# A change to a kernel

A Trainium2 kernel in Tile for eight cores. Each change is traced through the code before it is run; then its result is given, and at the end why.

## The inputs

From the reference program:

~~~python
D_MODEL = 1024
BATCH = 1
SEQ = 512
DEPTH = 2
N_A_LAYERS = DEPTH // 2
N_B_LAYERS = DEPTH - N_A_LAYERS
S5_GROUP = 16
S5_GROUPS = D_MODEL // S5_GROUP
S5_STATE = 64
DT_MIN = 1e-3
DT_MAX = 1e-1
LAMBDA_RE_MAX = -1e-4
HEAD_DIM = 64
N_Q_HEADS = D_MODEL // HEAD_DIM
N_KV_HEADS = 4
Q_PER_KV = N_Q_HEADS // N_KV_HEADS
WINDOW = 128
BLOCK = 128
D_FF = 4 * D_MODEL
NORM_EPS = 1e-5
kernel_name = "yoco_s5_swa_sink_hybrid"
_drawn_inputs = setup_float32
def setup_float32(seed: int = 0) -> dict:
    key = jax.random.key(0)
    ks = jax.random.split(key, 26)
    f32 = jnp.float32
    nrm = lambda k, shape, s: jax.random.normal(k, shape, f32) * s
    G, P, GC, D = S5_GROUPS, S5_STATE, S5_GROUP, D_MODEL
    HQ = N_Q_HEADS * HEAD_DIM
    HKV = N_KV_HEADS * HEAD_DIM
    x = jax.random.normal(ks[0], (BATCH, SEQ, D), f32)
    norm_mix = 1.0 + nrm(ks[1], (DEPTH, D), 0.02)
    norm_mlp = 1.0 + nrm(ks[2], (DEPTH, D), 0.02)
    norm_kv = 1.0 + nrm(ks[3], (D,), 0.02)
    norm_final = 1.0 + nrm(ks[4], (D,), 0.02)
    s5_a_re = -0.5 + nrm(ks[5], (N_A_LAYERS, G, P), 0.01)
    s5_a_im = (jnp.pi * jnp.arange(P, dtype=f32))[None, None, :] + nrm(ks[6], (N_A_LAYERS, G, P), 0.01)
    s5_log_dt = jax.random.uniform(ks[7], (N_A_LAYERS, G), f32, math.log(DT_MIN), math.log(DT_MAX))
    s5_b_re = nrm(ks[8], (N_A_LAYERS, G, P, GC), (2.0 * GC) ** -0.5)
    s5_b_im = nrm(ks[9], (N_A_LAYERS, G, P, GC), (2.0 * GC) ** -0.5)
    s5_c_re = nrm(ks[10], (N_A_LAYERS, G, GC, P), P ** -0.5)
    s5_c_im = nrm(ks[11], (N_A_LAYERS, G, GC, P), P ** -0.5)
    s5_d = nrm(ks[12], (N_A_LAYERS, D), 1.0)
    s5_w_glu = nrm(ks[13], (N_A_LAYERS, D, 2 * D), D ** -0.5)
    s5_b_glu = nrm(ks[14], (N_A_LAYERS, 2 * D), 0.01)
    w_kv = nrm(ks[15], (D, 2 * HKV), D ** -0.5)
    b_kv = nrm(ks[16], (2 * HKV,), 0.01)
    w_q = nrm(ks[17], (N_B_LAYERS, D, HQ), D ** -0.5)
    b_q = nrm(ks[18], (N_B_LAYERS, HQ), 0.01)
    sinks = nrm(ks[19], (N_B_LAYERS, N_Q_HEADS), 0.5)
    w_o = nrm(ks[20], (N_B_LAYERS, HQ, D), HQ ** -0.5)
    b_o = nrm(ks[21], (N_B_LAYERS, D), 0.01)
    w_mlp_in = nrm(ks[22], (DEPTH, D, D_FF), D ** -0.5)
    w_mlp_out = nrm(ks[23], (DEPTH, D_FF, D), D_FF ** -0.5)
    return {"x": x, "norm_mix": norm_mix, "norm_mlp": norm_mlp, "norm_kv": norm_kv,
            "norm_final": norm_final, "s5_a_re": s5_a_re, "s5_a_im": s5_a_im,
            "s5_log_dt": s5_log_dt, "s5_b_re": s5_b_re, "s5_b_im": s5_b_im,
            "s5_c_re": s5_c_re, "s5_c_im": s5_c_im, "s5_d": s5_d, "s5_w_glu": s5_w_glu,
            "s5_b_glu": s5_b_glu, "w_kv": w_kv, "b_kv": b_kv, "w_q": w_q, "b_q": b_q,
            "sinks": sinks, "w_o": w_o, "b_o": b_o, "w_mlp_in": w_mlp_in,
            "w_mlp_out": w_mlp_out}
def setup_float32(seed=0):
    import zlib
    import numpy as np
    out = dict(_drawn_inputs(seed))
    spreads = {}
    factors = {'norm_mix': 6.371,
     'norm_kv': 8.0,
     'norm_final': 8.074,
     's5_a_re': 64.0,
     's5_b_glu': 8.0,
     'b_kv': 46.775,
     'b_q': 8.0,
     'sinks': 64.0,
     'b_o': 46.278}
    for name, (base, spread) in spreads.items():
        noise = np.random.default_rng([zlib.crc32(name.encode()), seed]).standard_normal(out[name].shape)
        drawn = base * np.exp(spread * noise) if base else spread * noise
        out[name] = __import__('jax').numpy.asarray(drawn.astype(out[name].dtype))
    for name, factor in factors.items():
        out[name] = (out[name] * factor).astype(out[name].dtype)
    return out
def setup_inputs():
    return {k: jnp.asarray(v).astype(jnp.bfloat16) for k, v in setup_float32(0).items()}
~~~

## The kernel

This version passes the check below.

~~~python
import numpy as np
import ml_dtypes
import concourse.bass as bass
from concourse import mybir
BF = mybir.dt.bfloat16
F32 = mybir.dt.float32
H16 = mybir.dt.float16
ALU = mybir.AluOpType
ACTF = mybir.ActivationFunctionType
AX = mybir.AxisListType
ALL = ("core_a", "core_b", "hbm")
G8 = [list(range(8))]
ENG3 = {mybir.EngineType.PE, mybir.EngineType.DVE, mybir.EngineType.Activation}
MAGIC = 12582912.0
EPS = 1e-5
TWO_PI = 6.2831853
def input_shard_spec():
    return {
        "s5_a_re": (None, ALL, None),
        "s5_a_im": (None, ALL, None),
        "s5_log_dt": (None, ALL),
        "s5_b_re": (None, ALL, None, None),
        "s5_b_im": (None, ALL, None, None),
        "s5_c_re": (None, ALL, None, None),
        "s5_c_im": (None, ALL, None, None),
        "s5_d": (None, ALL),
        "w_mlp_in": (None, None, ALL),
        "w_mlp_out": (None, ALL, None),
    }
def _consts():
    bf = ml_dtypes.bfloat16
    ident = np.eye(128, dtype=np.float32).astype(bf)
    fc = np.zeros((128, 78), np.float32)
    fc[:, 0:9] = np.arange(9)
    fc[:64, 9], fc[64:, 9] = .25, .5
    fc[:64, 10], fc[64:, 10] = .5, .75
    fc[:, 11] = .25
    fc[:64, 12], fc[64:, 12] = 1., -1.
    fc[:, 13] = TWO_PI * fc[:, 12]
    fc[:, 14:78] = np.arange(64)
    i = np.arange(64)[:, None]
    j = np.arange(192)[None, :]
    diff = i + 128 - j
    band = (diff >= 0) & (diff < 128)
    masks = np.zeros((8, 128, 192), np.float32)
    for r in range(8):
        ok = band & (64 * r - 128 + j >= 0)
        m = np.where(ok, 0.0, -1e30)
        masks[r] = np.concatenate([m, m], axis=0)
    return ident, fc, masks.reshape(1024, 192).astype(bf)
def kernel(tc, ins, outs):
    nc = tc.nc
    v_, s_, g_, t_, sy = nc.vector, nc.scalar, nc.gpsimd, nc.tensor, nc.sync
    out = outs[0]
    ident_np, fc_np, mask_np = _consts()
    ident_d = nc.inline_tensor(ident_np, name="c_ident")
    fc_d = nc.inline_tensor(fc_np, name="c_fc")
    mask_d = nc.inline_tensor(mask_np, name="c_mask")
    def bc(ap, axis, n):
        ap = ap.unsqueeze(axis)
        shp = list(ap.shape)
        shp[axis] = n
        return ap.to_broadcast(shp)
    def copyx(eng, o, i):
        if eng is s_:
            s_.copy(o, i)
        else:
            eng.tensor_copy(o, i)
    import contextlib
    with contextlib.ExitStack() as es:
        P = es.enter_context(tc.sbuf_pool(name="main", bufs=1))
        PS = es.enter_context(tc.psum_pool(name="ps", bufs=7))
        PZ = es.enter_context(tc.psum_pool(name="pz", bufs=1))
        def psum(shape, dt=F32, name="ps"):
            return PS.tile(shape, dt, tag="ps", name=name)
        def sb(shape, dt, name, tag=None):
            return P.tile(shape, dt, name=name, tag=tag or name)
        pid_s = sy.partition_id()
        pid_t = t_.partition_id()
        pid_v = v_.partition_id()
        x = ins["x"]
        X1 = sb([128, 4, 1024], BF, "X1", "big")
        ar = sb([16, 128], BF, "ar")
        dr = sb([8, 128], BF, "dr")
        ldt = sb([128, 8], BF, "ldt")
        ident = sb([128, 128], BF, "ident")
        fc = sb([128, 78], F32, "fc")
        Y = sb([128, 2, 8, 16], BF, "Y")
        Cn = sb([128, 2, 2, 64], BF, "Cn")
        sy.dma_start(out=ident[:], in_=ident_d[:, :])
        for i, nm in enumerate(["s5_a_re", "s5_a_im"]):
            sy.dma_start(out=ar[8 * i:8 * i + 8, :].rearrange("g (a p) -> g a p", a=2), in_=bc(ins[nm][0], 1, 2))
        sy.dma_start(out=ldt[:], in_=ins["s5_log_dt"][0].partition_broadcast(128))
        sy.dma_start(out=fc[:], in_=fc_d[:, :])
        xv = x[0].rearrange("(k t u) d -> t k u d", t=2, u=4)
        for i, nm in enumerate(["s5_c_re", "s5_c_im"]):
            sy.dma_start(out=Cn[:, i, :, :], in_=bc(ins[nm][0].rearrange("g c p -> (g c) p"), 1, 2))
        for q in range(2):
            for t2 in range(2):
                sy.dma_start(out=X1[64 * t2:64 * t2 + 64, 2 * q:2 * q + 2, :], in_=xv[t2][:, 2 * q:2 * q + 2, :])
        for i, nm in enumerate(["s5_b_re", "s5_b_im"]):
            for d in range(2):
                g_.dma_start(out=Y[64 * d:64 * d + 64, i, :, :], in_=ins[nm][0].rearrange("g p c -> p g c"))
        sy.dma_start(out=dr[:].rearrange("g (t c) -> g t c", t=8), in_=bc(ins["s5_d"][0].rearrange("(g c) -> g c", c=16), 1, 8))
        gm = sb([128, 128], BF, "gm")
        sy.dma_start(out=gm[:], in_=ins["norm_mix"][0, bass.ds(pid_s * 128, 128)].partition_broadcast(128))
        wglu = sb([128, 8, 2048], BF, "wglu", "W")
        xr = sb([64, 1024], BF, "xr")
        NV = 48
        vec = sb([NV, 128], BF, "vec")
        brow = sb([1, 3600], BF, "brow")
        mask = sb([128, 192], BF, "mask")
        rows = lambda ap: ap.rearrange("(m p) -> m p", p=128)
        small = [
            (xr[:], x[0, bass.ds(pid_s * 64, 64), :]),
            (brow[:, 0:2048], ins["s5_b_glu"][:, :]),
            (vec[8:24, :], ins["norm_mlp"][:, :].rearrange("l (m p) -> (l m) p", p=128)),
            (vec[0:8, :], rows(ins["norm_mix"][1])),
            (vec[24:32, :], rows(ins["norm_kv"][:])),
            (vec[32:40, :], rows(ins["b_o"][0])),
            (vec[40:48, :], rows(ins["norm_final"][:])),
        ]
        late_small = [
            (brow[:, 2048:2560], ins["b_kv"][:].unsqueeze(0)),
            (brow[:, 2560:3584], ins["b_q"][:, :]),
            (brow[:, 3584:3600], ins["sinks"][:, :]),
            (mask[:], mask_d[bass.ds(pid_s * 128, 128), :]),
        ]
        for kc in range(8):
            sy.dma_start(out=wglu[:, kc, :], in_=ins["s5_w_glu"][0, kc * 128:kc * 128 + 128, :])
            if kc < 7:
                sy.dma_start(out=small[kc][0], in_=small[kc][1])
        win, wout = [], []
        def load_in(l, wi, trig=None, qs=(0, 1)):
            for q in qs:
                d = sy.dma_start(out=wi[:, 4 * q:4 * q + 4, :],
                                 in_=ins["w_mlp_in"][l, 512 * q:512 * q + 512, :].rearrange("(a p) f -> p a f", p=128))
                if trig is not None:
                    after(d, trig)
            if qs[0] == 0:
                win.append(wi)
        def load_out(l, wo, trig, qs=(0, 1)):
            for q in qs:
                d = sy.dma_start(out=wo[:, 2 * q:2 * q + 2, :],
                                 in_=ins["w_mlp_out"][l, 256 * q:256 * q + 256, :].rearrange("(a p) f -> p a f", p=128))
                after(d, trig)
            if qs[0] == 0:
                wout.append(wo)
        wkv = sb([128, 8, 512], BF, "wkv")
        wq = sb([128, 8, 1024], BF, "wq")
        W2 = sb([128, 16384], BF, "W2", "W")
        wo_ = W2[:, 0:8192].rearrange("p (a f) -> p a f", a=8)
        def after(dma, trig):
            tc.add_manual_dep(dma.ins, trig.ins.name,
                              mybir.DependencyInfo(mybir.DependencyClass.Sync, mybir.DependencyReason.DATA), reason="pace")
        def load_kv(trig):
            after(sy.dma_start(out=wkv[:], in_=ins["w_kv"][:, :].rearrange("(a p) f -> p a f", p=128)), trig)
        wqr = W2[:, 8192:16384].rearrange("p (a f) -> p a f", a=8)
        def load_q(q, trig):
            after(sy.dma_start(out=wqr[:, 2 * q:2 * q + 2, :],
                               in_=ins["w_q"][0, 256 * q:256 * q + 256, :].rearrange("(a p) f -> p a f", p=128)), trig)
        def load_o(q, trig):
            if True:
                after(sy.dma_start(out=wo_[:, 4 * q:4 * q + 4, :],
                                   in_=ins["w_o"][0, 512 * q:512 * q + 512, :].rearrange("(a p) f -> p a f", p=128)), trig)
        tt = lambda o, a, b, op: v_.tensor_tensor(out=o, in0=a, in1=b, op=op)
        gt = lambda o, a, b, op: g_.tensor_tensor(out=o, in0=a, in1=b, op=op)
        tw = sb([128, 4], F32, "tw")
        preload = lambda i, src, fn: s_.activation(tw[:, i:i + 1], src, fn, scale=0.0)
        ones = sb([128, 128], BF, "ones")
        hones = sb([128, 128], H16, "hones")
        id2 = sb([128, 64], H16, "id2")
        pz = PZ.tile([128, 512], F32, name="pz")
        def warm(n):
            for _ in range(n):
                t_.matmul(pz[:].rearrange("p (a b) -> p a b", a=4), lhsT=ident[:], rhs=bc(ones[:], 1, 4), start=True, stop=True)
        nh = sb([128, 4], F32, "nh")
        qp = sb([128, 1], F32, "qp")
        Az = sb([128, 8, 144], H16, "Az")
        Az2 = sb([128, 8, 128], H16, "Az2")
        Bp = sb([128, 8, 240], H16, "Bp")
        zc = sb([128, 8, 65], H16, "zc")
        zs = sb([128, 8, 65], H16, "zs")
        id16 = sb([128, 128], H16, "id16")
        swp = sb([128, 128], H16, "swp")
        kva = sb([128, 4, 10, 64], H16, "kva")
        s5 = tc.manual_schedule(engines=ENG3 | {mybir.EngineType.Pool})
        s5.__enter__()
        v_.memset(ones[:], 1.0)
        v_.memset(hones[:], 0.0)
        for h in range(2):
            v_.memset(hones[64 * h:64 * h + 64, 64 * h:64 * h + 64], 1.0)
        v_.memset(nh[:], -0.5)
        v_.memset(qp[:], TWO_PI / 4)
        v_.memset(Bp[:, :, 0:112], 0.0)
        v_.memset(Bp[:, :, 128:240], 0.0)
        v_.memset(zc[:, :, 0:1], 0.0)
        r8m = sb([128, 8, 64], F32, "r8m")
        v_.memset(r8m[:, :, 0:1], 0.0)
        v_.memset(zs[:, :, 0:1], 0.0)
        v_.tensor_copy(tw[:, 3:4], ones[:, bass.ds(pid_v, 1)])
        preload(0, ones[:, 0:1], ACTF.Exp)
        hT = sb([128, 8, 64], F32, "hT")
        jv, off, oc = fc[:, 0:9], fc[:, 9:11], fc[:, 11:12]
        sg, sg2, kk = fc[:, 12:13], fc[:, 13:14], fc[:, 14:78]
        dt = sb([128, 8], F32, "dt")
        s_.activation(dt[:], ldt[:], ACTF.Exp)
        pa = psum([128, 16], BF, "pa")
        t_.transpose(pa[:], ar[:], ident[0:16, 0:16])
        v_.tensor_copy(id16[:], ident[:])
        for h in range(2):
            v_.tensor_copy(id2[64 * h:64 * h + 64, :], id16[64 * h:64 * h + 64, 64 * h:64 * h + 64])
        v_.tensor_copy(swp[:, 0:64], id16[:, 64:128])
        v_.tensor_copy(swp[:, 64:128], id16[:, 0:64])
        lre = sb([128, 8], F32, "lre")
        aim = sb([128, 8], F32, "aim")
        dsk = sb([128, 8], F32, "dsk")
        red = sb([128, 8], F32, "red")
        f = sb([128, 8], F32, "f")
        f8 = sb([128, 2, 8], F32, "f8")
        mg = sb([128, 160], F32, "mg")
        an = sb([128, 160], F32, "an")
        rn = sb([128, 160], F32, "rn")
        lgj = lambda t: t[:, 0:144].rearrange("p (l g j) -> p l g j", l=2, g=8)
        jb = bc(bc(jv, 1, 2), 2, 8)
        v_.tensor_scalar(out=lre[:], in0=pa[:, 0:8], scalar1=-1e-4, scalar2=None, op0=ALU.min)
        v_.tensor_copy(aim[:], pa[:, 8:16])
        tt(red[:], lre[:], dt[:], ALU.mult)
        v_.scalar_tensor_tensor(out=f[:], in0=aim[:], scalar=0.15915494309189535, in1=dt[:], op0=ALU.mult, op1=ALU.mult)
        v_.tensor_scalar(out=f8[:, 0], in0=f[:], scalar1=8.0, scalar2=None, op0=ALU.mult)
        v_.tensor_scalar(out=f8[:, 1], in0=f8[:, 0], scalar1=MAGIC, scalar2=MAGIC, op0=ALU.add, op1=ALU.subtract)
        tt(f8[:, 0], f8[:, 0], f8[:, 1], ALU.subtract)
        a2 = sb([128, 8, 64], F32, "a2")
        rc = sb([128, 512], F32, "rc")
        rs_ = sb([128, 512], F32, "rs_")
        a2f = a2[:].rearrange("p g k -> p (g k)")
        gt(a2[:], bc(kk, 1, 8), bc(f8[:, 0], 2, 64), ALU.mult)
        tt(lgj(mg), jb, bc(bc(red[:], 1, 2), 3, 9), ALU.mult)
        v_.tensor_copy(mg[:, 144:160].rearrange("p (a g) -> p a g", a=2), bc(red[:], 1, 2))
        s_.activation(mg[:], mg[:], ACTF.Exp)
        preload(1, mg[:, 0:1], ACTF.Sin)
        ss = sb([128, 4], F32, "ss")
        junk = sb([128, 1024], BF, "junk", "part0")
        def square(u):
            s_.activation(junk[:], X1[:, u, :], ACTF.Square, accum_out=ss[:, u:u + 1])
        tt(lgj(an), jb, bc(bc(f[:], 1, 2), 3, 9), ALU.mult)
        tt(lgj(an), lgj(an), bc(bc(off, 2, 8), 3, 9), ALU.add)
        v_.tensor_scalar(out=an[:, 144:152], in0=f[:], scalar1=0.25, scalar2=None, op0=ALU.add)
        v_.tensor_copy(an[:, 152:160], f[:])
        v_.tensor_scalar(out=rn[:], in0=an[:], scalar1=MAGIC, scalar2=MAGIC, op0=ALU.add, op1=ALU.subtract)
        tt(an[:], an[:], rn[:], ALU.subtract)
        s_.activation(an[:], an[:], ACTF.Sin, scale=TWO_PI)
        ka = sb([128, 6, 8], F32, "ka")
        tt(ka[:, 0], lre[:], lre[:], ALU.mult)
        tt(ka[:, 1], aim[:], aim[:], ALU.mult)
        tt(ka[:, 0], ka[:, 0], ka[:, 1], ALU.add)
        v_.reciprocal(ka[:, 0], ka[:, 0])
        v_.tensor_scalar(out=rs_[:], in0=a2f, scalar1=MAGIC, scalar2=MAGIC, op0=ALU.add, op1=ALU.subtract)
        tt(rs_[:], a2f, rs_[:], ALU.subtract)
        pc = psum([128, 2, 128], BF, "pc")
        for i in range(2):
            t_.transpose(pc[:, i, :], Cn[:, i].rearrange("p a b -> p (a b)"), ident[:])
        pdk = psum([128, 8], BF, "pdk")
        t_.transpose(pdk[:], dr[:], ident[0:8, 0:8])
        CT = sb([128, 2, 8, 16], BF, "CT")
        for u in range(4):
            square(u)
            if u == 0:
                s_.copy(CT[:].rearrange("p a g c -> p a (g c)"), pc[:])
        s_.copy(dsk[:], pdk[:])
        s_.copy(r8m[:, :, 1:64], bc(lgj(mg)[:, 0, :, 8], 2, 63))
        s_.activation(rc[:], rs_[:], ACTF.Abs)
        s_.activation(rs_[:], rs_[:], ACTF.Sin, scale=sg2)
        s_.activation(rc[:], rc[:], ACTF.Sin, scale=-TWO_PI, bias=qp[:])
        L = sb([128, 160], F32, "L")
        tt(L[:], an[:], mg[:], ALU.mult)
        Lv = lgj(L)
        c1, s1 = L[:, 144:152], L[:, 152:160]
        Am = sb([128, 8, 9, 16], H16, "Am")
        At = sb([128, 8, 9, 16], H16, "At")
        stt = v_.scalar_tensor_tensor
        stt(out=ka[:, 1], in0=c1, scalar=-1.0, in1=lre[:], op0=ALU.add, op1=ALU.mult)
        tt(ka[:, 2], s1, aim[:], ALU.mult)
        stt(out=ka[:, 4], in0=c1, scalar=-1.0, in1=aim[:], op0=ALU.add, op1=ALU.mult)
        tt(ka[:, 3], s1, lre[:], ALU.mult)
        tt(ka[:, 1], ka[:, 1], ka[:, 2], ALU.add)
        tt(ka[:, 3], ka[:, 3], ka[:, 4], ALU.subtract)
        stt(out=ka[:, 4], in0=ka[:, 1], scalar=sg, in1=ka[:, 0], op0=ALU.mult, op1=ALU.mult)
        stt(out=ka[:, 5], in0=ka[:, 3], scalar=sg, in1=ka[:, 0], op0=ALU.mult, op1=ALU.mult)
        E = sb([128, 2, 8, 8], F32, "E")
        Et = sb([128, 2, 8, 8], F32, "Et")
        kb = lambda i: bc(bc(ka[:, i], 1, 2), 3, 8)
        Lr = Lv[:, :, :, 7::-1]
        tt(E[:], Lr, kb(4), ALU.mult)
        tt(Et[:], Lr, kb(5), ALU.mult)
        tt(E[:, 0], E[:, 0], Et[:, 1], ALU.add)
        tt(E[:, 1], E[:, 1], Et[:, 0], ALU.subtract)
        VT = sb([128, 8, 8, 16], H16, "VT")
        Vt = sb([128, 8, 8, 16], H16, "Vt", "part3")
        tt(Vt[:], bc(Y[:, 1], 2, 8), bc(E[:, 1], 3, 16), ALU.mult)
        tt(VT[:], bc(Y[:, 0], 2, 8), bc(E[:, 0], 3, 16), ALU.mult)
        tt(VT[:], VT[:], Vt[:], ALU.add)
        v_.tensor_copy(Bp[:, :, 112:128], VT[:, :, 7, :])
        rsx = sb([128, 4], F32, "rsx")
        gt(At[:], bc(CT[:, 1], 2, 9), bc(Lv[:, 1], 3, 16), ALU.mult)
        g_.tensor_scalar(out=ss[:], in0=ss[:], scalar1=1.0 / 1024, scalar2=EPS, op0=ALU.mult, op1=ALU.add)
        gt(rsx[:], ss[:], nh[:], ALU.pow)
        gt(Am[:], bc(CT[:, 0], 2, 9), bc(Lv[:, 0], 3, 16), ALU.mult)
        for i in range(10):
            t_.matmul(pz[:].rearrange("p (a b) -> p a b", a=4), lhsT=CT[:, 0].rearrange("p g c -> p (g c)"), rhs=bc(ones[:], 1, 4), start=True, stop=True)
        pv_ = psum([128, 8, 128], H16, "pv")
        for g in range(8):
            t_.transpose(pv_[:, g, :], VT[:, g].rearrange("p t c -> p (t c)"), id16[:])
        V = sb([128, 8, 128], H16, "V")
        for h in range(2):
            s_.copy(V[:, 4 * h:4 * h + 4], pv_[:, 4 * h:4 * h + 4])
        preload(2, rc[:, 0:1], ACTF.Gelu_apprx_tanh)
        warm(4)
        un = sb([128, 8, 4, 16], H16, "un")
        for u in range(4):
            stt(out=un[:, :, u, :], in0=X1[:, u, bass.ds(pid_v * 128, 128)].rearrange("p (g c) -> p g c", c=16),
                scalar=rsx[:, u:u + 1], in1=gm[:].rearrange("p (g c) -> p g c", c=16), op0=ALU.mult, op1=ALU.mult)
        pu = psum([128, 8, 64], H16, "pu")
        for g in range(8):
            for t2 in range(2):
                h = slice(64 * t2, 64 * t2 + 64)
                t_.transpose(pu[h, g, :], un[h, g].rearrange("p u c -> p (u c)"), id16[h, h])
        U = sb([128, 8, 64], H16, "U")
        tt(Az[:].rearrange("p g (j c) -> p g j c", c=16), Am[:], At[:], ALU.add)
        v_.tensor_copy(U[:], pu[:])
        Ud = sb([128, 8, 64], H16, "Ud")
        gt(Ud[:], U[:], bc(dsk[:], 2, 64), ALU.mult)
        for q in range(2):
            ps2 = psum([128, 4, 128], F32, "ps2")
            t_.matmul(ps2[:], lhsT=swp[:], rhs=Az[:, 4 * q:4 * q + 4, 16:144], start=True, stop=True)
            s_.copy(Az2[:, 4 * q:4 * q + 4, :], ps2[:])
        p1 = psum([128, 8, 64], F32, "p1")
        p2 = psum([128, 8, 64], F32, "p2")
        for g in range(8):
            t_.matmul(p1[:, g, :], lhsT=V[:, g, :], rhs=U[:, g, :], start=True, stop=True)
        for g in range(8):
            t_.matmul(p2[0:64, g, :], lhsT=V[:, g, 64:128], rhs=U[:, g, :], start=True, stop=True)
            t_.matmul(p2[64:128, g, :], lhsT=V[:, g, 0:64], rhs=U[:, g, :], start=True, stop=True)
        w1 = sb([128, 512], H16, "w1")
        w2 = sb([128, 512], H16, "w2")
        rh = sb([128, 2, 512], H16, "rh")
        tt(w1[:], p1[:].rearrange("p g k -> p (g k)"), rc[:], ALU.mult)
        tt(w2[:], p2[:].rearrange("p g k -> p (g k)"), rs_[:], ALU.mult)
        tt(w1[:], w1[:], w2[:], ALU.add)
        s_.copy(rh[:, 0], rc[:])
        s_.copy(rh[:, 1], rs_[:])
        z = sb([128, 512], H16, "z")
        v_.tensor_tensor_scan(out=z[:], data0=r8m[:].rearrange("p g k -> p (g k)"), data1=w1[:], initial=0.0,
                              op0=ALU.mult, op1=ALU.add)
        tt(zc[:, :, 1:65], z[:].rearrange("p (g k) -> p g k", g=8), rh[:, 0].rearrange("p (g k) -> p g k", g=8), ALU.mult)
        tt(zs[:, :, 1:65], z[:].rearrange("p (g k) -> p g k", g=8), rh[:, 1].rearrange("p (g k) -> p g k", g=8), ALU.mult)
        MT = sb([128, 8, 128], H16, "MT")
        for q in range(2):
            pm = psum([128, 4, 128], F32, "pm")
            for g4 in range(4):
                g = 4 * q + g4
                for tp in range(8):
                    t_.matmul(pm[:, g4, 16 * tp:128], lhsT=Bp[:, g, 112 - 16 * tp:240 - 16 * tp],
                              rhs=Az[:, g, 0:128 - 16 * tp], start=(tp == 0), stop=(tp == 7), skip_group_check=True)
            s_.copy(MT[:, 4 * q:4 * q + 4, :], pm[:])
        py = psum([128, 4, 128], F32, "py")
        terms = [(lambda g: U[:, g, :], lambda g: MT[:, g, :]), (lambda g: Ud[:, g, :], lambda g: id16[:]),
                 (lambda g: zc[:, g, 0:64], lambda g: Az[:, g, 16:144]), (lambda g: zs[:, g, 0:64], lambda g: Az2[:, g])]
        for i, (lt, rt_) in enumerate(terms):
            for g4 in range(4):
                for gh in range(2):
                    g = gh * 4 + g4
                    t_.matmul(py[64 * gh:64 * gh + 64, g4, :], lhsT=lt(g), rhs=rt_(g), start=(i == 0 and g4 == 0), stop=(i == 3),
                              skip_group_check=True)
        yg = sb([128, 8, 4, 16], H16, "yg")
        s_.activation(yg[:].rearrange("p t g c -> p g t c"), py[:].rearrange("p g (t c) -> p g t c", c=16), ACTF.Gelu_apprx_tanh)
        ysb = sb([128, 8, 64], H16, "ysb")
        yv = ysb[:].rearrange("p s (k t) -> p t (s k)", t=8)
        for b in range(2):
            pt = psum([128, 4, 64], H16, f"pt{b}")
            for t in range(4 * b, 4 * b + 4):
                for gh in range(2):
                    h = slice(64 * gh, 64 * gh + 64)
                    t_.transpose(pt[h, t - 4 * b, :], yg[h, t].rearrange("p g c -> p (g c)"), id16[h, h])
            copyx(s_ if b == 0 else v_, yv[:, 4 * b:4 * b + 4, :], pt[:])
        px = psum([128, 8, 64], BF, "px")
        for m in range(8):
            t_.transpose(px[:, m, :], xr[:, 128 * m:128 * m + 128], ident[0:64, 0:64])
        s_.copy(hT[:], px[:])
        pvec = psum([128, NV], BF, "pvec")
        t_.transpose(pvec[:], vec[0:NV, :], ident[0:NV, 0:NV])
        vc = sb([128, NV], F32, "vc")
        s_.copy(vc[:], pvec[:])
        gmix1, gmlp, gkv, bo, gfin = vc[:, 0:8], [vc[:, 8:16], vc[:, 16:24]], vc[:, 24:32], vc[:, 32:40], vc[:, 40:48]
        s5.__exit__(None, None, None)
        ya = sb([128, 8, 64], H16, "ya")
        with tc.collective(replica_groups=G8, shared_outs=[ya[:]], sems=1) as cc:
            n = cc.remote_dma_broadcast_einops(ya[:], ysb[:], remote_sem=cc.sems[0], rearrange="R p S f -> S p R f")
            trig = cc.last_trigger
            cc.wait_inc(cc.sems[0], n, acquire=[ya[:]])
        for _ in range(5):
            t_.matmul(pz[:], lhsT=id16[:], rhs=ysb[:].rearrange("p a b -> p (a b)"), start=True, stop=True)
        load_in(0, sb([128, 8, 512], BF, "win0"), trig)
        for o, i in late_small:
            after(sy.dma_start(out=o, in_=i), trig)
        sqs = sb([128, 8, 64], BF, "sqs")
        class Stats:
            def __init__(self):
                self.ps = psum([128, 64], F32, "pms")
            def piece(self, m0, m1):
                self.square(m0, m1)
                self.sum(m0, m1)
            def square(self, m0, m1):
                s_.activation(sqs[:, m0:m1], hT[:, m0:m1], ACTF.Square)
            def sum(self, m0, m1):
                for m in range(m0, m1):
                    t_.matmul(self.ps[:], lhsT=ones[:], rhs=sqs[:, m, :], start=(m == 0), stop=(m == 7))
            def done(self):
                ms = P.tile([128, 64], F32, name="ms", tag="ms", bufs=2)
                v_.tensor_scalar(out=ms[:], in0=self.ps[:], scalar1=1.0 / 1024, scalar2=EPS, op0=ALU.mult, op1=ALU.add)
                return ms
        def mlp(l, produce, post, loads=None, late=None, more=lambda i: None, perm=lambda kc: None):
            hg = P.tile([128, 4, 2, 64], H16, name=f"hg{l}", tag="hg")
            ag = [P.tile([128, 8, 2, 64], H16, name=f"ag{l}{q}", tag=f"ag{q}") for q in range(4)]
            with tc.collective(replica_groups=G8, shared_outs=[a[:] for a in ag], sems=4) as cc:
                for q in range(4):
                    produce(q)
                    tt(hg[:, q], hT[:, 2 * q:2 * q + 2, :], bc(gmlp[l][:, 2 * q:2 * q + 2], 2, 64), ALU.mult)
                    n = cc.remote_dma_broadcast_einops(ag[q][:], hg[:, q], remote_sem=cc.sems[q], repeat="R p k f -> S p R k f")
                    cc.wait_inc(cc.sems[q], n, acquire=[ag[q][:]])
                trig = cc.last_trigger
            if loads:
                loads(trig)
            st = Stats()
            for q in range(4):
                st.square(2 * q, 2 * q + 2)
            if l == 0:
                preload(3, sqs[:, 7, 0:1], ACTF.Sqrt)
            act = [P.tile([128, 512], BF, name=f"act{l}{m}", tag=f"act{m}") for m in range(4)]
            pu_ = [psum([128, 512], F32, f"up{l}{m}") for m in range(4)]
            for q in range(4):
                order = [(k, m) for k in range(2) for m in range(4)] if q < 3 else [(k, m) for m in range(4) for k in range(2)]
                for k, m in order:
                    t_.matmul(pu_[m][:].rearrange("p (r t) -> p r t", r=8), lhsT=win[l][:, 2 * q + k, 128 * m:128 * m + 128],
                              rhs=ag[q][:, :, k, :], start=(q == 0 and k == 0), stop=(q == 3 and k == 1))
            st.sum(0, 8)
            ms = st.done()
            rms = sb([128, 64], F32, f"rms{l}")
            for m in range(4):
                rl = P.tile([128, 512], H16, name="rl", tag="rl", bufs=2)
                s_.activation(rl[:], pu_[m][:], ACTF.Relu)
                tt(act[m][:], rl[:], rl[:], ALU.mult)
            v_.reciprocal(rms[:], ms[:])
            blocks = ((0, 3), (3, 5), (5, 7), (7, 8))
            part = [P.tile([128, b1 - b0, 512], BF, name=f"part{l}{b0}", tag=f"part{b0}") for b0, b1 in blocks]
            red_ = [P.tile([128, 8, b1 - b0, 64], BF, name=f"red{l}{b0}", tag=f"red{b0}") for b0, b1 in blocks]
            with tc.collective(replica_groups=G8, shared_outs=[r[:] for r in red_], sems=4) as cc:
                for n2, (b0, b1) in enumerate(blocks):
                    for n in range(b0, b1):
                        for c0, c1 in ((0, 512),) if n < 7 else ((0, 256), (256, 512)):
                            pd = psum([128, c1 - c0], F32, "pd")
                            for m in range(4):
                                t_.matmul(pd[:], lhsT=wout[l][:, m, 128 * n:128 * n + 128], rhs=act[m][:, c0:c1], start=(m == 0), stop=(m == 3))
                            copyx(s_ if n % 2 and c1 != 256 else v_, part[n2][:, n - b0, c0:c1], pd[:])
                        perm(n)
                    k = cc.remote_dma_broadcast_einops(red_[n2][:], part[n2][:], remote_sem=cc.sems[n2],
                                                       rearrange="R p n (S t) -> S p R n t")
                    cc.wait_inc(cc.sems[n2], k, acquire=[red_[n2][:]])
                trig = cc.last_trigger
            if late:
                late(trig)
            psm = {}
            def total(*pieces):
                m0, m1 = blocks[pieces[0]][0], blocks[pieces[-1]][1]
                psm[m0] = psum([128, m1 - m0, 64], F32, "psm")
                for n2 in pieces:
                    b0, b1 = blocks[n2]
                    for r in range(8):
                        t_.matmul(psm[m0][:, b0 - m0:b1 - m0], lhsT=ident[:], rhs=red_[n2][:, r], start=(r == 0), stop=(r == 7))
            def apply(m0, m1):
                tm = P.tile([128, m1 - m0, 64], F32, name="tm", tag="tm", bufs=2)
                tt(tm[:], psm[m0][:], bc(rms[:], 1, m1 - m0), ALU.mult)
                tt(hT[:, m0:m1, :], hT[:, m0:m1, :], tm[:], ALU.add)
                post[0](m0, m1)
            with tc.manual_schedule(engines=ENG3):
                total(0, 1)
                total(2)
                apply(0, 5)
                post[1](0, 5)
                apply(5, 7)
                total(3)
                more(0)
                apply(7, 8)
                post[1](5, 7)
                more(1)
                post[1](7, 8)
        th = sb([128, 8, 64], F32, "th")
        def glu(q):
            sl = slice(2 * q, 2 * q + 2)
            pgat = psum([128, 2, 64], F32, "pgat")
            pval = psum([128, 2, 64], F32, "pval")
            for pp, off in ((pgat, 1024), (pval, 0)):
                for i in range(2):
                    c = off + 128 * (2 * q + i)
                    t_.matmul(pp[:, i, :], lhsT=brow[0:1, c:c + 128], rhs=ones[0:1, 0:64], start=(i == 0), stop=False, skip_group_check=True)
                for i in range(2):
                    c = off + 128 * (2 * q + i)
                    for kc in range(8):
                        t_.matmul(pp[:, i, :], lhsT=wglu[:, kc, c:c + 128], rhs=ya[:, kc, :],
                                  start=False, stop=(kc == 7), skip_group_check=True)
            s_.activation(th[:, sl], pgat[:], ACTF.Tanh, scale=0.5)
            v_.scalar_tensor_tensor(out=th[:, sl], in0=th[:, sl], scalar=1.0, in1=pval[:], op0=ALU.add, op1=ALU.mult)
            v_.scalar_tensor_tensor(out=hT[:, sl], in0=th[:, sl], scalar=0.5, in1=hT[:, sl], op0=ALU.mult, op1=ALU.add)
        hk = sb([128, 8, 64], H16, "hk")
        hq = sb([128, 8, 64], H16, "hq")
        at = {}
        def kv_scale(m0, m1):
            tt(hk[:, m0:m1], hT[:, m0:m1], bc(gkv[:, m0:m1], 2, 64), ALU.mult)
            if m0 == 0:
                at["st"] = Stats()
                at["pk"] = psum([128, 4, 64], F32, "pk")
            at["st"].square(m0, m1)
        def kv_mm(m0, m1):
            pk = at["pk"]
            for kc in range(m0, m1):
                for m in range(4):
                    t_.matmul(pk[:, m, :], lhsT=wkv[:, kc, 128 * m:128 * m + 128], rhs=hk[:, kc, :],
                              start=(m == 0 and kc == 0), stop=False, skip_group_check=True)
            at["st"].sum(m0, m1)
        def q_hn(m0, m1):
            sl = slice(m0, m1)
            tt(hq[:, sl], hT[:, sl], bc(gmix1[:, sl], 2, 64), ALU.mult)
        def q_kc(kc):
            if kc == 0:
                at["pq"] = psum([128, 2, 4, 64], F32, "pq")
            for m in range(8):
                t_.matmul(at["pq"][:, m // 4, m % 4, :], lhsT=wq[:, kc, 128 * m:128 * m + 128], rhs=hq[:, kc, :],
                          start=(m == 0 and kc == 0), stop=False, skip_group_check=True)
        def q_more(i):
            if i == 0:
                q_hn(0, 4)
            else:
                for kc in range(2):
                    q_kc(kc)
        bq = sb([1, 8, 128], BF, "bq")
        pair = lambda ap: ap.rearrange("p (a r m d) -> p a m r d", a=2, r=2, m=4)
        unpair = lambda ap: ap.rearrange("p (a m r d) -> p a m r d", a=2, r=2, m=4)
        m8 = sb([128, 8, 194], BF, "m8")
        def mid_loads(trig):
            load_out(0, sb([128, 4, 1024], BF, "wout0"), trig)
            for q in range(4):
                load_q(q, trig)
            load_kv(trig)
            for kc in range(2):
                g_.tensor_copy(unpair(wq[:, kc, :]), pair(wqr[:, kc, :]))
            psk = psum([128, 8], F32, "psk")
            for h in range(2):
                t_.matmul(psk[64 * h:64 * h + 64, :], lhsT=ones[0:1, 0:64],
                          rhs=brow[0:1, 3584:3600].rearrange("o (m r) -> r o m", r=2)[h], start=True, stop=True)
            g_.tensor_copy(m8[:, :, 0:192], bc(mask[:], 1, 8))
            g_.memset(m8[:, :, 193:194], -1e30)
            s_.mul(m8[:, :, 192], psk[:], 8.0)
            s_.copy(unpair(bq[:].rearrange("p m d -> p (m d)")), pair(brow[:, 2560:3584]))
        def perm_q(n):
            if n < 6:
                copyx(v_ if n % 2 else s_, unpair(wq[:, n + 2, :]), pair(wqr[:, n + 2, :]))
        mlp(0, glu, (kv_scale, kv_mm), mid_loads, lambda trig: load_o(0, trig), q_more, perm_q)
        pk = at["pk"]
        man = tc.manual_schedule(engines=ENG3)
        man.__enter__()
        ms = at["st"].done()
        rt = sb([128, 64], F32, "rt")
        s_.activation(rt[:], ms[:], ACTF.Sqrt)
        irs = sb([1, 64], H16, "irs")
        s_.copy(irs[:], rt[0:1, :])
        rs = sb([128, 64], F32, "rs")
        v_.reciprocal(rs[:], rt[:])
        for m in range(4):
            t_.matmul(pk[:, m, :], lhsT=brow[0:1, 2048 + 128 * m:2176 + 128 * m], rhs=irs[:], start=False, stop=True, skip_group_check=True)
        kvm = sb([128, 4, 64], H16, "kvm")
        tt(kvm[:], pk[:], bc(rs[:], 1, 4), ALU.mult)
        g_.memset(kva[:, :, 0:2, :], 0.0)
        with tc.collective(replica_groups=G8, shared_outs=[kva[:]], sems=1) as cc:
            n = cc.remote_dma_broadcast_einops(kva[:, :, 2:10, :], kvm[:], remote_sem=cc.sems[0], repeat="R p m f -> S p m R f")
            trig = cc.last_trigger
            cc.wait_inc(cc.sems[0], n, acquire=[kva[:]])
        load_o(1, trig)
        load_in(1, W2[:, 8192:12288].rearrange("p (a f) -> p a f", a=8), trig)
        load_out(1, W2[:, 12288:16384].rearrange("p (a f) -> p a f", a=4), trig)
        preload(1, rt[:, 0:1], ACTF.Exp)
        qT = sb([128, 2, 4, 64], H16, "qT")
        q_hn(4, 8)
        for kc in range(2, 8):
            q_kc(kc)
        pq = at["pq"]
        for m in range(8):
            t_.matmul(pq[:, m // 4, m % 4, :], lhsT=bq[0:1, m, :], rhs=irs[:], start=False, stop=True, skip_group_check=True)
        kw = sb([128, 2, 3, 64], H16, "kw")
        psc, nm, pr, dn, dg = {}, {}, {}, {}, {}
        vw1 = sb([128, 2, 128], H16, "vw1")
        vw2 = sb([128, 2, 128], H16, "vw2")
        def scores(jj):
            for c, j in ((0, 2 * jj), (0, 2 * jj + 1), (1, 2 * jj), (1, 2 * jj + 1)):
                hh = slice(64 * (j % 2), 64 * (j % 2) + 64)
                t_.matmul(psc[j][:, c, 0:192], lhsT=qT[hh, j // 2, 2 * c:2 * c + 2, :].rearrange("p a t -> p (a t)"),
                          rhs=kw[hh, j // 2].rearrange("p s t -> p (s t)"), start=False, stop=True, skip_group_check=True)
        def smax(j):
            nm[j] = sb([128, 2], F32, f"nm{j}")
            v_.reduce_max(out=nm[j][:], in_=psc[j][:], axis=AX.X)
            v_.tensor_scalar(out=nm[j][:], in0=nm[j][:], scalar1=-0.125, scalar2=None, op0=ALU.mult)
            pr[j] = sb([128, 2, 194], H16, f"pr{j}")
            dn[j] = sb([128, 2], F32, f"dn{j}")
            for c in range(2):
                s_.activation(pr[j][:, c, :], psc[j][:, c, :], ACTF.Exp, bias=nm[j][:, c:c + 1], scale=0.125,
                              accum_out=dn[j][:, c:c + 1])
        def snorm(j):
            v_.reciprocal(dn[j][:], dn[j][:])
            dg[j] = sb([128, 2, 64], H16, f"dg{j}")
            gt(dg[j][:], bc(id2[:], 1, 2), bc(dn[j][:], 2, 64), ALU.mult)
        pps, pos, p1s, p2s = {}, {}, {}, {}
        rb = [sb([128, 2, 64], F32, f"rb{j}") for j in range(4)]
        def ptrans(j):
            pp = pps[j] = psum([128, 2, 2, 128], H16, f"pp{j}")
            for c in range(2):
                t_.transpose(pp[:, 0, c, :], pr[j][:, c, 0:128], id16[:])
                t_.transpose(pp[:, 1, c, :], pr[j][:, c, 64:192], id16[:])
        def pcopy(j):
            pp = pps[j]
            p1s[j] = sb([128, 2, 128], H16, f"p1s{j}")
            p2s[j] = sb([128, 2, 128], H16, f"p2s{j}")
            v_.tensor_copy(p1s[j][:], pp[:, 0])
            s_.copy(p2s[j][64:128], pp[64:128, 1])
        oT = sb([128, 8, 64], H16, "oT")
        def pv(j):
            pos[j] = psum([128, 2, 2, 64], F32, f"po{j}")
            po = pos[j][:, 0]
            t_.matmul(pos[j][:, 1], lhsT=hones[:], rhs=dg[j][:], start=True, stop=True)
            vt, vs = j // 2, slice(64 * (j % 2), 64 * (j % 2) + 64)
            for k in range(2):
                for h2 in range(2):
                    hh = slice(64 * h2, 64 * h2 + 64)
                    w, p = (vw1[:, vt, vs], p1s[j][:, :, hh]) if k == 0 else (vw2[64:128, vt, vs], p2s[j][64:128, :, hh])
                    t_.matmul(po[hh], lhsT=w, rhs=p, start=(k == 0), stop=(k == 1), skip_group_check=True)
        def pvc(j):
            v_.tensor_copy(rb[j][:], pos[j][:, 1])
            tt(oT[:, 2 * j:2 * j + 2, :], pos[j][:, 0], rb[j][:], ALU.mult)
        for j in range(4):
            psc[j] = psum([128, 2, 194], F32, f"sc{j}")
            t_.matmul(psc[j][:].rearrange("p c k -> p (c k)"), lhsT=ident[:], rhs=m8[:, 2 * j:2 * j + 2, :].rearrange("p c k -> p (c k)"),
                      start=True, stop=False, skip_group_check=True)
        for jj in range(2):
            tt(qT[:, jj], pq[:, jj], bc(rs[:], 1, 4), ALU.mult)
        v_.tensor_copy(kw[:], kva[:, 0:2, bass.ds(pid_v, 3), :])
        for jj in range(2):
            scores(jj)
        pvt = psum([128, 2, 2, 128], H16, "pvt")
        for vt in range(2):
            t_.transpose(pvt[:, vt, 0, :], kva[:, 2 + vt, bass.ds(pid_t, 2), :].rearrange("p s j -> p (s j)"), id16[:])
            t_.transpose(pvt[:, vt, 1, :], kva[:, 2 + vt, bass.ds(pid_t + 1, 2), :].rearrange("p s j -> p (s j)"), id16[:])
        warm(4)
        smax(0)
        smax(1)
        ptrans(0)
        warm(1)
        smax(2)
        snorm(0)
        ptrans(1)
        v_.tensor_copy(vw1[:], pvt[:, :, 0, :])
        s_.copy(vw2[64:128], pvt[64:128, :, 1, :])
        pcopy(0)
        smax(3)
        snorm(1)
        pv(0)
        ptrans(2)
        pcopy(1)
        pv(1)
        snorm(2)
        pvc(0)
        ptrans(3)
        pcopy(2)
        pv(2)
        snorm(3)
        pvc(1)
        pcopy(3)
        pv(3)
        hb = sb([128, 8, 64], F32, "hb", "th")
        g_.tensor_tensor(out=hb[:], in0=hT[:], in1=bc(bo, 2, 64), op=ALU.add)
        pvc(2)
        pvc(3)
        preload(2, dn[3][:, 0:1], ACTF.Sqrt)
        man.__exit__(None, None, None)
        def oproj(q):
            po2 = psum([128, 2, 64], F32, "po2")
            for i in range(2):
                n = 2 * q + i
                for x_, m in enumerate(range(8)):
                    t_.matmul(po2[:, i, :], lhsT=wo_[:, m, 128 * n:128 * n + 128], rhs=oT[:, m, :], start=(x_ == 0), stop=(x_ == 7))
            tt(hT[:, 2 * q:2 * q + 2], hb[:, 2 * q:2 * q + 2], po2[:], ALU.add)
        hf = sb([128, 8, 64], H16, "hf")
        fin = {}
        def fin_scale(m0, m1):
            s_.activation(sqs[:, m0:m1], hT[:, m0:m1], ACTF.Square)
            tt(hf[:, m0:m1], hT[:, m0:m1], bc(gfin[:, m0:m1], 2, 64), ALU.mult)
        def fin_mm(m0, m1):
            if m0 == 0:
                fin["pfs"] = [psum([128, 1], F32, f"pfs{h}") for h in range(2)]
                fin["pf"] = psum([128, 4, 128], H16, "pf")
            for m in range(m0, m1):
                for h in range(2):
                    t_.matmul(fin["pfs"][h][64 * h:64 * h + 64, :], lhsT=sqs[:, m, :], rhs=ones[:, 0:1], start=(m == 0), stop=(m == 7))
                h = m // 4
                t_.transpose(fin["pf"][64 * h:64 * h + 64, m % 4, :], hf[:, m, :], id16[:])
        mlp(1, oproj, (fin_scale, fin_mm))
        rf = sb([128, 1], F32, "rf")
        for h in range(2):
            hh = slice(64 * h, 64 * h + 64)
            v_.tensor_scalar(out=rf[hh, :], in0=fin["pfs"][h][hh, :], scalar1=1.0 / 1024, scalar2=EPS, op0=ALU.mult, op1=ALU.add)
        s_.activation(rf[:], rf[:], ACTF.Sqrt)
        v_.reciprocal(rf[:], rf[:])
        of = sb([128, 512], BF, "of")
        v_.tensor_scalar(out=of[:], in0=fin["pf"][:].rearrange("p a b -> p (a b)"), scalar1=rf[:], scalar2=None, op0=ALU.mult)
        og = sb([128, 8, 512], BF, "og", "big")
        with tc.collective(replica_groups=G8, shared_outs=[og[:]], sems=1) as cc:
            n = cc.remote_dma_broadcast_einops(og[:], of[:], remote_sem=cc.sems[0], repeat="R p f -> S p R f")
            cc.wait_inc(cc.sems[0], n, acquire=[og[:]])
        for h in range(2):
            (sy if h else s_).dma_start(out=out[0].rearrange("(s t) f -> t s f", t=64)[:, :, 512 * h:512 * h + 512],
                                        in_=og[64 * h:64 * h + 64])
~~~

## The check

Each version is built for the chip and then run in the instruction-level simulator with its race detector on. The run must end, and the outputs must be finite and agree with the reference within bounds. A version can fail by a data race, a semaphore race, a deadlock, NaN or inf, wrong values, a read of memory that it has not written, or a refusal by the build. The simulator fills memory that was never written with NaN and refuses most reads of bytes that still belong to an earlier tile. Tile gives a tile its slot at its first write; tiles of one tag take their slots in the order in which the code first writes them, while other ready work may be reordered; a deadlock over slots is found when the kernel is built.

## Change 1, to the kernel above

~~~diff
--- before.py
+++ after.py
@@ -2,6 +2,8 @@
 import ml_dtypes
 import concourse.bass as bass
 from concourse import mybir
+from concourse.kernels.custom_comms.operand import get_peer_info
+from concourse.libnrt import PhysicalAddress, logical_to_physical_core_id
 BF = mybir.dt.bfloat16
 F32 = mybir.dt.float32
 H16 = mybir.dt.float16
@@ -721,8 +723,14 @@
         v_.tensor_scalar(out=of[:], in0=fin["pf"][:].rearrange("p a b -> p (a b)"), scalar1=rf[:], scalar2=None, op0=ALU.mult)
         og = sb([128, 8, 512], BF, "og", "big")
         with tc.collective(replica_groups=G8, shared_outs=[og[:]], sems=1) as cc:
-            n = cc.remote_dma_broadcast_einops(og[:], of[:], remote_sem=cc.sems[0], repeat="R p f -> S p R f")
-            cc.wait_inc(cc.sems[0], n, acquire=[og[:]])
+            for arm in tc.SwitchCoreId([mybir.EngineType.Pool]):
+                rank = arm.logical % 8
+                pa = lambda r: PhysicalAddress.from_phys(logical_to_physical_core_id(arm.logical - rank + r, arm.node_id_4), node_id=arm.node_id_4)
+                to = get_peer_info(arm.pa, pa(0))
+                cc.remote_dma(og[:, rank], of[:], remote_sem=cc.sems[0], pid=to.peer_pid, routing_id=to.peer_routing_id, dma_engine_mask=to.peer_dma_mask)
+                if rank == 0:
+                    n = sum(get_peer_info(pa(r), pa(0)).peer_dma_mask.bit_count() for r in range(8))
+                    cc.wait_inc(cc.sems[0], n, acquire=[og[:]])
         for h in range(2):
             (sy if h else s_).dma_start(out=out[0].rearrange("(s t) f -> t s f", t=64)[:, :, 512 * h:512 * h + 512],
                                         in_=og[64 * h:64 * h + 64])
~~~

### Trace

1. The hunks, in order.
 - Imports: `get_peer_info`, `PhysicalAddress`, `logical_to_physical_core_id`. No memory is touched.
 - Final collective: `remote_dma_broadcast_einops(og[:], of[:], ...)` becomes a `tc.SwitchCoreId([mybir.EngineType.Pool])` with one arm per core. Each arm issues one `cc.remote_dma(og[:, rank], of[:], ...)` aimed at `pa(0)`. `wait_inc` moves under `if rank == 0`, with a recomputed `n`. The buffers are `of` (128 x 512 bf16), `og` (128 x 8 x 512 bf16, tag "big") and `cc.sems[0]`.
 - Unchanged below: two `dma_start` calls read `og[64 * h:64 * h + 64]` into `out`, outside any arm.

2. Shapes. `og[:, rank]` is [128, 512] and `of[:]` is [128, 512], both bf16, so 1 KiB per partition. Rank 0 fills bytes 0 to 1023 of the row, rank 3 fills 3072 to 4095, rank 7 fills 7168 to 8191. The eight slots are disjoint and together cover all 8 KiB. On core 0 the layout equals the old `R p f -> S p R f` with S = 0. This closes.

3. Addressing. For `arm.logical` 5, `rank` is 5 and `pa(0)` is built from logical core 5 - 5 + 0 = 0. For 0 and 7 it is again 0. Of the eight cores' arms every `to` therefore names core 0, and none of them names another destination. The lambda `pa` closes over `rank` and `arm` but is called inside the same iteration, so late binding does no harm.

4. Semaphore count on core 0. Can the wait pass early or never? `n` sums `get_peer_info(pa(r), pa(0)).peer_dma_mask.bit_count()` for r = 0 to 7, and each sender passes `dma_engine_mask=to.peer_dma_mask` from the same call for its own r. If each engine in a mask posts one increment, the sum is the full total, and no proper subset of senders reaches it. The Trainium skill's DMA page says only the full count means that all data has landed; a wait on the total fits that. How `cc.remote_dma` signals is not in the printed lines.

5. Reuse on core 0. `og` shares tag "big" with `X1`, whose last reads are the `stt` lines writing `un`, long before. Could a peer write core 0's slot too soon? `shared_outs=[og[:]]` still declares the shared buffer to the collective. The handshake itself is not printed, but by data flow each peer's `of` depends on the MLP reductions, which depend on core 0's contributions made after `un`. The `X1` reads on core 0 precede those arrivals. This closes.

6. Cores 1 to 7. The loop over arms, by hand: core 1 sends `of` to core 0 and waits for nothing; core 4 the same; core 7 the same. Who writes `og` in the SBUF of core 4 before its output DMA? By step 3 all eight transfers land on core 0. The old line delivered to every S; it is gone. No local instruction writes `og`.

7. Is the read on core 4 skipped? The line `(sy if h else s_).dma_start(out=out[0]..., in_=og[64 * h:64 * h + 64])` stands after the `with`, under no condition on rank. For h = 0 it reads partitions 0 to 63, for h = 1 partitions 64 to 127, all eight slots each. Seven of the eight cores read all 8 KiB of every partition.

8. What lies there? `X1` is [128, 4, 1024] bf16, also 8 KiB per partition, in the single slot of "big" (`bufs=1`). The last physical writer is the load of `x` into `X1`. The bytes still belong to that earlier tile on cores 1 to 7, which the simulator refuses to let a read touch. Tile may count `og` as written, so the build need not object.

9. Could a hang come first? No wait on cores 1 to 7 refers to `cc.sems[0]`, so missing increments block nobody, and core 0 gets all eight transfers. Engine: the new arms run on Pool and touch only SBUF, never PSUM, so the Trainium skill's ban on GpSimd reaching PSUM is not met. Whether the builder accepts a `wait_inc` under `if rank == 0` is not shown.

10. Weighing. Core 0 should obtain the correct result. Cores 1 to 7 copy to `out` a tile no one has filled, on every schedule. The forecast is a refused read of another tile's leftover bytes; if that were not caught, the value on those cores would be `x`, a wrong result. A pass would need the seven cores' reads to go unexamined.

Verdict before the run: it reads memory that it has not written, or goes out of bounds (chance of passing: 15 in 100).

### Result

The version read memory that it had not written, or went out of bounds.

~~~text
concourse.bass_interp.WorkerFailure: Worker process crashed during simulation: 2 (exit code 1), 3 (exit code 1), 4 (exit code 1), 5 (exit code 1), 6 (exit code 1), 7 (exit code 1), 8 (exit code 1)
Worker 2 raised RuntimeError: Attempt to read data for sbuf tensor og_1564 (id: 179) accessed memory that's potentially conflicting with
- X1_109 (line 79, id: 6)
(The other workers' errors are in this exception's `raised`, and on stderr.)
~~~

## Why change 1 failed

Another version passed the same check. Against the failing version:

~~~diff
--- before.py
+++ after.py
@@ -712,7 +712,8 @@
                     t_.matmul(fin["pfs"][h][64 * h:64 * h + 64, :], lhsT=sqs[:, m, :], rhs=ones[:, 0:1], start=(m == 0), stop=(m == 7))
                 h = m // 4
                 t_.transpose(fin["pf"][64 * h:64 * h + 64, m % 4, :], hf[:, m, :], id16[:])
-        mlp(1, oproj, (fin_scale, fin_mm))
+        og = sb([128, 8, 512], BF, "og", "big")
+        mlp(1, oproj, (fin_scale, fin_mm), lambda trig: g_.memset(og[:], 0.0))
         rf = sb([128, 1], F32, "rf")
         for h in range(2):
             hh = slice(64 * h, 64 * h + 64)
@@ -721,7 +722,6 @@
         v_.reciprocal(rf[:], rf[:])
         of = sb([128, 512], BF, "of")
         v_.tensor_scalar(out=of[:], in0=fin["pf"][:].rearrange("p a b -> p (a b)"), scalar1=rf[:], scalar2=None, op0=ALU.mult)
-        og = sb([128, 8, 512], BF, "og", "big")
         with tc.collective(replica_groups=G8, shared_outs=[og[:]], sems=1) as cc:
             for arm in tc.SwitchCoreId([mybir.EngineType.Pool]):
                 rank = arm.logical % 8
~~~

Each arm builds `to` from `pa(0)`, so `cc.remote_dma(og[:, rank], of[:], ...)` delivers all eight slices to core 0. On the other seven cores nothing writes `og`. The two `dma_start` lines with `in_=og[64 * h:64 * h + 64]` still run there, under no rank condition. `og` and `X1` share tag "big", 8 KiB per partition each, so those bytes still hold `X1`; the message names that pair. Workers 2 to 8 fail and worker 1 does not, so worker 1 is likely rank 0. In the passing kernel, `repeat="R p f -> S p R f"` pushed to every core.

The deciding rule is the check's own: the simulator refuses most reads of bytes that still belong to an earlier tile. The seven cores do not hang: of the eight cores' arms only core 0's announces a count, and the join pads the other seven up to it.

The repair creates `og` before `mlp` and runs `g_.memset(og[:], 0.0)` on every core, so `og` itself is written before the read. It cures the undefined read, not the missing delivery: seven cores now store zeros to `out`. On a chip the failing version would likely make them store leftover `x` bytes (not run). Core 0's copy would not depend on that, and whether anyone uses the other copies is not printed.

The trace in hindsight. The forecast was right, by the real cause. Steps 6 to 8 decided it: one destination, an unconditional read, and `X1` as the earlier holder; the message names the read of `og` and `X1`, and worker 1 alone being spared fits the single destination. Step 9 is false in "No wait on cores 1 to 7 refers to `cc.sems[0]`": the reads of `og` after the join carry the largest count over the arms, and the join pads the arms that announce less, so those waits exist and are met. Its conclusion, no hang, stands. Step 6's "waits for nothing" is true at most of the arrivals in `og`, and only inside the arm, for the same reason. Step 10's fallback, that wrong values on the seven cores would fail the check, is not borne out: the repair leaves zeros there and passed, so a pass needed only that the tile `og` itself be written before those reads. The sizes hold: 1 KiB per slice, eight slices, 8 KiB. Step 4 rested on unprinted signalling of `cc.remote_dma`. The result settles that the build accepts `wait_inc` under `if rank == 0`.

To carry over. When a broadcast to all cores is replaced by sends to one core, check every later read of the destination tile that still runs on the others, and who wrote those bytes there.
